# A change to a kernel

A Trainium2 kernel in raw Bass. Each change is traced through the code before it is run; then its result is given, and at the end why.

## The inputs

From the reference program:

~~~python
D_MODEL = 1024
BATCH = 1
SEQ = 512
DEPTH = 2
CHUNK = 64
EPS = 1e-6
HEAD_DIM = 64
ATTN_WIDTH = D_MODEL // 2
ATTN_HEADS = ATTN_WIDTH // HEAD_DIM
ROPE_DIM = HEAD_DIM // 4
ROPE_THETA = 500000.0
IDX_HEADS = 4
IDX_DIM = 64
IDX_SCALE = (IDX_DIM ** -0.5) * (IDX_HEADS ** -0.5)
TOPK_MAX = 256
QBLOCK = 64
CONV_WIDTH = D_MODEL // 2
CONV_GROUPS = 8
CONV_K = 3
N_BRANCH = 2
MLP_HIDDEN = 4 * D_MODEL
PROJ_SIZES = (ATTN_WIDTH, ATTN_WIDTH, ATTN_WIDTH, IDX_HEADS * IDX_DIM, IDX_DIM, IDX_HEADS,
              CONV_WIDTH, CONV_WIDTH, CONV_WIDTH, N_BRANCH * D_MODEL)
IN_COLS = sum(PROJ_SIZES)
DEPTH_2 = 1
ATTN_WIDTH_2 = D_MODEL // 2
ATTN_HEAD_DIM = 64
N_ATTN_HEADS = ATTN_WIDTH_2 // ATTN_HEAD_DIM
MLSTM_WIDTH = D_MODEL - ATTN_WIDTH_2
N_MLSTM_HEADS = 4
MLSTM_HEAD_DIM = MLSTM_WIDTH // N_MLSTM_HEADS
MLSTM_CHUNK = 64
CONV_WIDTH_2 = 4
DILATED_PATTERNS = ((128, 1), (512, 4), (2048, 16))
ATTN_BLOCK = 128
ATTN_SCALE = ATTN_HEAD_DIM ** -0.5
N_MOD = 6
def setup_inputs(seed=0):
    out = dict(first_inputs(seed))
    for name, value in second_inputs(seed + 1).items():
        if name != "x":
            out[name + "_2"] = value
    return out
def setup_inputs(seed=0):
    import zlib
    import numpy as np
    out = dict(_drawn_inputs(seed))
    spreads = {}
    factors = {'g_mix_2': 5.21,
     'b_conv_2': 64.0,
     'b_igate_2': 64.0,
     'q_norm_g_2': 8.0,
     'k_norm_g_2': 8.0,
     'mlstm_norm_g_2': 22.047,
     'g_ffn_2': 11.193}
    for name, (base, spread) in spreads.items():
        noise = np.random.default_rng([zlib.crc32(name.encode()), seed]).standard_normal(out[name].shape)
        drawn = base * np.exp(spread * noise) if base else spread * noise
        out[name] = __import__('jax').numpy.asarray(drawn.astype(out[name].dtype))
    for name, factor in factors.items():
        out[name] = (out[name] * factor).astype(out[name].dtype)
    return out
~~~

## The kernel

This version passes the check below. Parts that the changes do not touch are left out, as marked.

~~~python
import numpy as np
from contextlib import ExitStack
import concourse.bass as bass
from concourse import mybir
F32 = mybir.dt.float32
F32R = mybir.dt.float32r
ALU = mybir.AluOpType
ACT = mybir.ActivationFunctionType
AX_X = mybir.AxisListType.X
P = 128
S = 512
D = 1024
KT = D // P
LAYERS = 2
HEADS, HD = 8, 64
IDX_HEADS = 4
TOPK = min(256, S // 4)
ATT = HEADS * HD
AT = ATT // P
TT = S // P
MH = 4
# ... lines 22 to 31 left out
C_QA, C_KA, C_VA, C_IF, C_QM, C_KM, C_VM, C_OG, C_OUT, C_FF = 0, 2, 4, 6, 7, 9, 11, 13, 15, 19
HEAD2_SLOT = 2 * C_IF
SECOND_BLOCKS = C_FF + sum(n + 4 for n in FF_TILES)
BLOCKS = LAYERS * LAYER_BLOCKS + SECOND_BLOCKS
def first_tile(j):
    return 2 * j + 2 * min(max(j - B_YCONV, 0), 2) + 2 * min(max(j - B_YATT, 0), 2)
LAYER_TILES = first_tile(LAYER_BLOCKS)
# ... lines 39 to 48 stand in the diff
    0, 8, 16, 24, 32, 64, 65, 66, 70, 118, 126, 127, 128, 136)
def nth(layer, per_layer, k, step=1):
    return layer * (per_layer * step) + k * step + step
def two_blocks(nc, weights, ada, consts, rope, tri_bias, mult_bias, tri_mask, layer_params, params, x_in, selectors, out):
    with ExitStack() as ctx:
        def sb(name, shape, dt=F32, scope=ctx):
            return scope.enter_context(nc.sbuf_tensor(name, shape, dt))
        x = sb("x", [P, KT, S])
        a_hi = sb("a_hi", [P, KT, S], F32R)
        a_lo = sb("a_lo", [P, KT, S], F32R)
        w_raw = sb("w_raw", [P, 2, BLK])
        w_hi = sb("w_hi", [P, 2, BLK], F32R)
        w_lo = sb("w_lo", [P, 2, BLK], F32R)
        v = sb("v", [P, TT, ATT])
        y_hi = sb("y_hi", [P, AT, S], F32R)
        y_lo = sb("y_lo", [P, AT, S], F32R)
        yc = sb("yc", [P, KT, S])
# ... lines 66 to 72 stand in the diff
        lp = sb("lp", [P, LP_N])
        sp = sb("sp", [P, SP_N])
        mod = sb("mod", [P, 48])
        gs = sb("gs", [P, 2 * KT])
        cs = sb("cs", [P, KT])
        iw = sb("iw", [P, TT, IDX_HEADS])
        top = sb("top", [P, 3, 8])
        peak = sb("peak", [P, 4 * TT])
        nudge = sb("nudge", [P, 1])
        acol = sb("acol", [P, 2, TT, MH])
        qcol = sb("qcol", [P, 3, 32])
        mcol = sb("mcol", [P, 4, MH, TT])
        mt = sb("mt", [P, S])
        one = ExitStack()
        q = sb("q", [P, AT, S], F32, one)
        k = sb("k", [P, AT, S], F32, one)
        iq = sb("iq", [P, 2, S], F32, one)
        ik = sb("ik", [P, 1, S], F32, one)
        pr = sb("pr", [P, TRI[TT]], F32, one)
        pt = sb("pt", [P, TRT[TT]], F32, one)
        one.close()
        two = ExitStack()
        b_hi = sb("b_hi", [P, KT, S], F32R, two)
        b_lo = sb("b_lo", [P, KT, S], F32R, two)
        two.close()
        one.enter_context(nc.sbuf_tensor("region_1", [P, 2 * KT * S], F32))
        ctx.enter_context(one)
        ps = [ctx.enter_context(nc.psum_tensor(f"ps{b}", [P, S], F32)) for b in range(8)]
        def sem(name):
            return ctx.enter_context(nc.semaphore(name))
# ... lines 103 to 109 left out
        bank_free = [sem(f"bank_free{b}") for b in range(4)]
# ... lines 111 to 115 left out
        sq_used = sem("sq_used")
        sq_summed = sem("sq_summed")
        ss_done = sem("ss_done")
        ms_ready = sem("ms_ready")
        root_ready = sem("root_ready")
# ... lines 121 to 129 stand in the diff
        cy_ready = sem("cy_ready")
        cy_hi = sem("cy_hi")
        cy_split = sem("cy_split")
        gate_ready = sem("gate_ready")
        gate_tanh = sem("gate_tanh")
# ... lines 135 to 202 left out
        rot_m, ident, ones, half = (kc[:, c:c + P] for c in (K_ROT, K_ID, K_ONES, K_HALF))
        acc = yc[:, KT - 1, :]
        nms, nroot, ntmp = g[:, 2, :], g[:, 3, :], g[:, 6, :]
        ada_w = v
        ada_p = yc[:, 0:4, :].rearrange("p a b -> p (a b)")
        ada_s = yc[:, 4, 0:256]
# ... lines 209 to 219 stand in the diff
        def _(sync):
            sync.dma_start(w_raw[:, 0, :], weights[0]).then_inc(w_loaded[0], 16)
            for e in range(2):
                sync.dma_start(x[:, 4 * e:4 * e + 4, :], x_in[4 * e * P:4 * (e + 1) * P].rearrange("(n p) t -> p n t", p=P)
# ... lines 224 to 237 left out
        def _(pool):
# ... lines 239 to 247 left out
        def _(pe):
# ... lines 249 to 257 left out
            def tile(L, t, s, deep, c0, hi, lo, m=P, depth=None, ready=None):
                pe.wait_ge(bank_free[t % 4], nth(L, LAYER_TILES // 4, t // 4))
                product(ps[t % 4][0:m, :], s, deep, depth or deep, c0, m,
                        lambda kt: hi[:, kt, :], lambda kt: lo[:, kt, :], ready)
# ... lines 262 to 271 left out
            def token_tile(L, t, s, parts, c0, n):
                pe.wait_ge(bank_free[t % 4], nth(L, LAYER_TILES // 4, t // 4))
                for tt, col in parts:
                    o = ps[t % 4][:, col:col + n]
                    for kt in range(KT):
                        ah, al = (m[:, kt, tt * P:(tt + 1) * P] for m in (a_hi, a_lo))
                        wh, wl = wcols(w_hi, s, KT, kt, c0, n), wcols(w_lo, s, KT, kt, c0, n)
                        nc.tensor.matmul(o, ah, wh, start=kt == 0, stop=False)
                        nc.tensor.matmul(o, ah, wl, start=False, stop=False)
                        last = nc.tensor.matmul(o, al, wh, start=False, stop=kt == KT - 1)
                last.then_inc(tile_done, 1)
            def sum_squares(L, which):
                pe.wait_ge(sq_summed, nth(L, 2, which if which < 2 else 1))
                for tt in range(TT):
                    last = nc.tensor.matmul(ps[6][:, tt:tt + 1], acc[:, tt * P:(tt + 1) * P], ones[:, 0:1],
                                            start=True, stop=True)
                last.then_inc(ss_done, 1)
            def turn_rms(L, which):
                pe.wait_ge(rms_spread, nth(L, 2, which))
                for tt in range(TT):
                    last = nc.tensor.transpose(ps[6][:, tt * P:(tt + 1) * P], g[:, 2, tt * P:(tt + 1) * P], ident)
                last.then_inc(rms_turned, 1)
            def scores(L, h):
                rows = slice(HD * (h % 2), HD * (h % 2) + HD)
# ... lines 296 to 299 left out
            def transposes(L, h):
                pe.wait_ge(probs_ready, nth(L, HEADS, h))
                for j in range(TT):
                    for i in range(j, TT):
                        last = nc.tensor.transpose(key_bank[j][:, (i - j) * P:(i - j + 1) * P],
                                                   pr[:, TRI[i] + j * P:TRI[i] + (j + 1) * P], ident)
                last.then_inc(probs_turned, 1)
            def values(L, h):
# ... lines 308 to 310 left out
                rows = slice(HD * (h % 2), HD * (h % 2) + HD)
                for j in range(TT):
                    last = nc.tensor.matmul(ps[7][rows, j * P:], v[:, j, h * HD:(h + 1) * HD],
                                            pt[:, TRT[j]:TRT[j + 1]], start=j == 0, stop=j == TT - 1)
                last.then_inc(head_done, 1)
            def beside(L, s):
                if s == 0:
# ... lines 318 to 335 stand in the diff
                    for i in range(1, TT):
                        last = nc.tensor.matmul(query_bank[i], iq[rows, h // 2, i * P:(i + 1) * P],
                                                ik[rows, 0, 0:(i + 1) * P], start=True, stop=True)
                    last.then_inc(logits_done, 1)
                h, part = divmod(s - HEAD_SLOT, 2)
                if part == 1 and 0 <= h < HEADS:
                    transposes(L, h)
                if part == 0 and 1 <= h <= HEADS:
                    if h == 1:
                        pe.wait_ge(v_ready, nth(L, 1, 0))
# ... lines 346 to 352 stand in the diff
                for j in range(B_MLP):
                    s, t = j % 2, first_tile(j)
                    pe.wait_ge(w_lo_ready, nth(L, LAYER_BLOCKS, j))
# ... lines 356 to 362 stand in the diff
                            token_tile(L, t + u, s, [(2 * u, 0), (2 * u + 1, 256)], 0, 256)
                            beside(L, t + u)
                    elif B_YCONV <= j < B_G1 or B_YATT <= j < B_MIX:
                        if j == B_YCONV:
                            pe.wait_ge(cy_split, nth(L, AT, AT - 1))
                        if j == B_YATT:
                            pe.wait_ge(y_split, nth(L, AT, AT - 1))
                        for u in range(4):
                            tile(L, t + u, s, AT, u * P, y_hi, y_lo)
                            if u % 2 and j < B_G1:
                                beside(L, 2 * j + u // 2)
                    else:
                        src = (b_hi, b_lo) if j >= B_MIX else (a_hi, a_lo)
                        if j == B_IQ:
                            for u in range(2):
                                pe.wait_ge(bank_free[u], nth(L, LAYER_TILES // 4, 0))
# ... lines 379 to 391 left out
                def chunk(c, first):
                    for b in range(8):
                        pe.wait_ge(w_lo_ready, nth(L, LAYER_BLOCKS, c * 8 + (B_MLP + b)))
                        if first and b == 0:
                            for u in range(2):
                                pe.wait_ge(bank_free[u], nth(L, LAYER_TILES // 4, first_tile(B_MLP) // 4))
                            tile_pair((ps[0][:, :], ps[1][:, :]), 0, (a_hi, a_lo),
# ... lines 399 to 401 left out
                        for u in range(2):
                            n = 2 * b + u
                            pe.wait_ge(bank_free[n % 4], nth(L, LAYER_TILES // 4, c * 4 + (first_tile(B_MLP) + n) // 4))
                            src = (a_hi, a_lo) if b < 4 else (b_hi, b_lo)
# ... lines 406 to 427 left out
            pe.wait_ge(rms_ready, nth(L, 2, 0))
# ... lines 429 to 435 left out
            def start_pair(t, s, base):
                for u in range(2):
                    pe.wait_ge(bank_free[(t + u) % 4], nth(L, LAYER_TILES // 4, (t + u) // 4))
                tile_pair((ps[t % 4][:, :], ps[t % 4 + 1][:, :]), s, (a_hi, a_lo),
                          lambda kt: pe.wait_ge(xm_split, base + kt + 1))
# ... lines 441 to 457 left out
            for j in range(C_OUT):
# ... lines 459 to 462 left out
                for u in range(2):
# ... lines 464 to 482 left out
                    if part == 0 and 0 <= h < HEADS:
                        if h == 0:
                            pe.wait_ge(qk_normed, 2 * AT)
# ... lines 486 to 493 left out
            def m_start(h):
                if h > 0:
                    pe.wait_ge(m_gap, h)
                nc.tensor.matmul(ps[7][:, :], sel[:, h * P:(h + 1) * P], row_g, start=True, stop=True).then_inc(m_bc, 1)
# ... lines 498 to 515 left out
            for b in range(4):
                pe.wait_ge(bank_free[b], nth(L, LAYER_TILES // 4, (2 * C_OUT - b + 3) // 4))
            pe.wait_ge(head_copied, nth(L, HEADS, HEADS - 1))
            pe.wait_ge(a_cols, 1)
            pe.wait_ge(mc_silu, 2 * MH)
# ... lines 521 to 539 left out
            pe.wait_ge(y_split, nth(L, AT, AT - 1))
            for kt in range(KT):
                for j in (C_OUT, C_OUT + 1) if kt >= AT else (C_OUT + 1, C_OUT):
# ... lines 543 to 546 left out
                    if kt >= AT:
                        pe.wait_ge(m_split, kt - AT + 1)
# ... lines 549 to 561 left out
            for j in range(C_OUT + 2, C_FF):
                pe.wait_ge(w_lo_ready, nth(L, LAYER_BLOCKS, j))
                for u in range(2):
                    t = 2 * j + u
                    pe.wait_ge(bank_free[t % 4], nth(L, LAYER_TILES // 4, t // 4))
# ... lines 567 to 593 left out
        def _(act):
            def w_split(L, n, at=0):
                act.wait_ge(w_loaded[n % 2], nth(L, LAYER_BLOCKS // 2, at * 4 + n // 2, 16))
                nc.scalar.activation(w_hi[:, n % 2, :], w_raw[:, n % 2, :], ACT.Copy).then_inc(w_hi_ready, 1)
            def x_parts(n, gain):
                nc.scalar.activation(a_hi[:, n, :], x[:, n, :], ACT.Copy, scale=gain).then_inc(x_hi, 1)
                nc.scalar.activation(g[:, n % 2, :], x[:, n, :], ACT.Square).then_inc(x_sq, 1)
            def root(L, which):
                act.wait_ge(ms_ready, nth(L, 2, which))
                nc.scalar.activation(rms_col[:, 8:12], rms_col[:, 4:8], ACT.Sqrt).then_inc(root_ready, 1)
# ... lines 604 to 609 left out
            def turned(L, h):
                act.wait_ge(probs_turned, nth(L, HEADS, h))
                nc.scalar.activation(pt[:, TRT[0]:TRT[1]], ps[4][:, :], ACT.Copy)
                nc.scalar.activation(pt[:, TRT[1]:TRT[2]], ps[5][:, 0:384], ACT.Copy)
                nc.scalar.activation(pt[:, TRT[3]:TRT[4]], ps[5][:, 384:512], ACT.Copy)
                nc.scalar.activation(pt[:, TRT[2]:TRT[3]], ps[6][:, 0:256], ACT.Copy)
                act.drain().then_inc(pt_ready, 1)
            def head_out(L, h):
                act.wait_ge(head_done, nth(L, HEADS, h))
                rows = slice(HD * (h % 2), HD * (h % 2) + HD)
                nc.scalar.activation(q[rows, h // 2, :], ps[7][rows, :], ACT.Copy).then_inc(head_copied, 1)
            def y_high(L, i):
                act.wait_ge(head_copied, nth(L, HEADS, 2 * i + 1))
                nc.scalar.activation(y_hi[:, i, :], q[:, i, :], ACT.Copy).then_inc(y_hi_ready, 1)
# ... lines 624 to 626 left out
            for dst, src in ((kc[:, :], consts), (cs_rope[:, :, :], rope), (bias[:, 0:P], tri_bias)):
                act.dma_start(dst, src).then_inc(setup_loaded, 16)
            w_split(0, 0)
            for n in range(KT):
                if n % 4 == 0:
                    act.wait_ge(x_loaded[n // 4], 16)
                if n >= 2:
                    act.wait_ge(sq_used, n - 1)
                x_parts(n, sp[:, SP_G0 + n:SP_G0 + n + 1])
# ... lines 636 to 647 stand in the diff
                                  ).then_inc(lp_loaded, 16)
                    root(L, 0)
                if 2 * B_V <= s < 2 * B_CONV:
                    if s == 2 * B_V:
                        act.wait_ge(rms_ready, nth(L, 2, 0))
                    col, u = (s - 2 * B_V) // 2 * 256, s % 2
                    for e in range(2):
                        last = nc.scalar.activation(v[:, 2 * u + e, col:col + 256], ps[b][:, 256 * e:256 * e + 256],
                                                    ACT.Copy, scale=rms_col[:, 2 * u + e:2 * u + e + 1])
                    last.then_inc(bank_free[b], 1)
                    if s == 2 * B_CONV - 1:
                        act.drain().then_inc(v_ready, 1)
                if 2 * B_CONV <= s < 2 * B_YCONV and (s - 2 * B_CONV) % 6 >= 4:
                    i = 2 * ((s - 2 * B_CONV) // 6) + s % 2
                    act.wait_ge(cy_ready, nth(L, AT, i))
                    nc.scalar.activation(y_hi[:, i, :], g[:, 6 + s % 2, :], ACT.Copy).then_inc(cy_hi, 1)
                h, part = divmod(s - HEAD_SLOT, 2)
# ... lines 665 to 670 left out
                if s in Y_SLOT:
                    y_high(L, Y_SLOT.index(s))
# ... lines 673 to 676 left out
            with act.Fori(0, LAYERS) as L:
                for j in range(B_MLP):
                    t0, t1 = first_tile(j), first_tile(j + 1)
                    for t in range(t0, t1):
# ... lines 681 to 685 left out
                        elif j < B_G1:
                            n = t - first_tile(B_YCONV)
                            nc.scalar.activation(yc[:, n, :], ps[t % 4][:, :], ACT.Copy
                                                 ).then_inc(bank_free[t % 4], 1)
# ... lines 690 to 693 left out
                        elif j < B_MIX:
                            n = t - first_tile(B_YATT)
                            act.wait_ge(merged_ready, nth(L, KT, n))
                            nc.scalar.activation(b_hi[:, n, :], g[:, n, :], ACT.Copy, scale=0.5).then_inc(merged_hi, 1)
# ... lines 698 to 704 left out
                def chunk(c, last):
                    for n in range(16):
# ... lines 707 to 714 left out
                        if n < 8:
                            act.wait_ge(h_ready, nth(L, 8 * CHUNKS, c * 8 + n))
                            nc.scalar.activation(b_hi[:, n, :], g[:, 6 + n % 2, :], ACT.Copy).then_inc(h_hi, 1)
# ... lines 718 to 725 left out
            for dst, src in second:
                act.dma_start(dst, src).then_inc(second_loaded, 16)
# ... lines 728 to 732 left out
            def modulated(base, shift):
                for n in range(KT):
                    act.wait_ge(xm_ready, base + n + 1)
# ... lines 736 to 744 left out
            for j in range(C_OUT):
                for u in range(2):
# ... lines 747 to 751 left out
                    if j < C_VA:
                        if t >= 2:
                            act.wait_ge(qn_ss, t - 1)
                        dst = q[:, t, :] if t < AT else k[:, t - AT, :]
                        nc.scalar.activation(dst, ps[b][:, :], ACT.Copy)
                        nc.scalar.activation(g[:, t % 2, :], ps[b][:, :], ACT.Square).then_inc(qn_sq, 1)
                        act.drain().then_inc(bank_free[b], 1)
                    if t in (AT, 2 * AT):
                        act.wait_ge(qn_ms, t // AT)
                        nc.scalar.activation(qcol[:, 1, :], qcol[:, 0, :], ACT.Sqrt).then_inc(qn_root, 1)
                    if C_VA <= j < C_IF or C_VM <= j < C_OG:
                        first = C_VA if j < C_IF else C_VM
                        dst, col = (v, mv)[first == C_VM], (j - first) * 256
# ... lines 765 to 767 left out
                        last.then_inc(bank_free[b], 1)
# ... lines 769 to 782 left out
                    if C_OG <= j:
                        i = t - 2 * C_OG
                        nc.scalar.activation(og[i], ps[b][:, :], ACT.Tanh, scale=0.5).then_inc(bank_free[b], 1)
                        if i == MH - 1:
                            act.drain().then_inc(og_ready, 1)
                    if t == 2 * C_IF + 1:
# ... lines 789 to 793 left out
                        nc.scalar.activation(row_e, row_e, ACT.Ln, bias=1.0).then_inc(f_log, 1)
# ... lines 795 to 801 left out
            act.wait_ge(mc_silu, 2 * MH)
            nc.scalar.activation(row_e, row_b, ACT.Exp, scale=-1.0).then_inc(m_exp, 1)
            def m_high(h):
                act.wait_ge(m_out, h + 1)
                nc.scalar.activation(a_hi[:, h, :], g[:, 4 + h, :], ACT.Copy, scale=0.5).then_inc(m_hi, 1)
# ... lines 807 to 830 left out
            for nt in FF_TILES:
                for b in range(nt + 4):
                    for u in range(2):
# ... lines 834 to 836 left out
                        if b < nt and b % 2 == 0:
# ... lines 838 to 842 left out
                            act.drain().then_inc(bank_free[(2 * j + u) % 4], 1)
                        elif b < nt:
                            n = hid + b - 1 + u
                            act.wait_ge(h_ready, nth(L, 8 * CHUNKS, n))
                            nc.scalar.activation(b_hi[:, n - hid, :], g[:, 6 + u, :], ACT.Copy).then_inc(h_hi, 1)
# ... lines 848 to 850 left out
        def _(dve):
            def tt(out_, a, b_, op):
                return nc.vector.tensor_tensor(out_, a, b_, op)
            def take(L, t, out_, scale):
                dve.wait_ge(tile_done, nth(L, LAYER_TILES, t))
                tt(out_, ps[t % 4][:, :], scale, ALU.mult).then_inc(bank_free[t % 4], 1)
# ... lines 857 to 868 left out
            def norm(L, which):
# ... lines 870 to 875 left out
                nc.vector.tensor_copy(g[:, 2, :].rearrange("p (t c) -> p t c", t=TT),
                                      rms_col[:, 0:TT].unsqueeze(2).to_broadcast([P, TT, P])).then_inc(rms_spread, 1)
                dve.wait_ge(rms_turned, nth(L, 2, which))
                nc.vector.tensor_copy(rms[:, :], ps[6][:, :]).then_inc(rms_ready, 1)
# ... lines 880 to 894 left out
            for b in range(4):
                nc.vector.memset(top[:, 0, b:b + 1], 0.0).then_inc(bank_free[b], 1)
# ... lines 897 to 915 left out
            def mask_scores(L, h, scale):
                dve.wait_ge(scores_done, nth(L, HEADS, h))
                nc.vector.memset(nudge[:, :], 0.0)
                for i in range(TT):
                    nc.vector.tensor_tensor_reduce(out=pr[:, TRI[i]:TRI[i + 1]], in0=query_bank[i],
                                                   in1=bias[:, TRI[i]:TRI[i + 1]], scale=scale, scalar=-3.0e38,
                                                   op0=ALU.add, op1=ALU.max, accum_out=peak[:, i:i + 1])
# ... lines 923 to 932 left out
            def y_low(L, i):
                dve.wait_ge(y_hi_ready, nth(L, AT, i))
                tt(y_lo[:, i, :], q[:, i, :], f32(y_hi[:, i, :]), ALU.subtract).then_inc(y_split, 1)
            def gate_finish(L, i):
# ... lines 937 to 939 left out
                nc.vector.scalar_tensor_tensor(yc[:, i, :], g[:, i, :], 1.0, yc[:, i, :], ALU.add, ALU.mult)
                dve.drain()
            def convolve(L, s):
# ... lines 943 to 945 left out
                if kind == 0:
                    take(L, s, first, rms[:, :])
                elif kind == 1:
                    take(L, s, second, rms[:, :])
# ... lines 950 to 954 left out
                    for back in (1, 2):
                        dve.drain()
                        nc.vector.scalar_tensor_tensor(second[:, back:], first[:, 0:S - back], w[2 - back],
                                                       second[:, back:], ALU.mult, ALU.add)
                    dve.drain()
                else:
                    take(L, s, first, rms[:, :])
                    dve.drain()
                    tt(first, first, second, ALU.mult).then_inc(cy_ready, 1)
                    dve.wait_ge(cy_hi, nth(L, AT, i))
                    tt(y_lo[:, i, :], first, f32(y_hi[:, i, :]), ALU.subtract).then_inc(cy_split, 1)
                    dve.drain()
# ... lines 967 to 992 stand in the diff
                    dve.wait_ge(logits_done, nth(L, IDX_HEADS, h))
                    for i in range(1, TT):
                        to = (bias if h == 0 else pr)[:, TRI[i]:TRI[i + 1]]
                        last = nc.vector.tensor_scalar(to, query_bank[i], 0.0, iw[:, i, h:h + 1], ALU.max, ALU.mult)
                    last.then_inc(logits_used, 1)
                    dve.drain()
                    if h > 0:
                        tt(bias[:, TRI[1]:], bias[:, TRI[1]:], pr[:, TRI[1]:], ALU.add)
                        dve.drain()
                    if h == IDX_HEADS - 1:
# ... lines 1003 to 1005 left out
                if TOPK_SLOT <= s < TOPK_SLOT + TOPK // 8:
                    rows = [bias[:, TRI[i]:TRI[i + 1]] for i in range(1, TT)]
                    for i, row in enumerate(rows):
                        nc.vector.max(top[:, i, :], row)
                    dve.drain()
                    for i, row in enumerate(rows):
                        nc.vector.match_replace(row, top[:, i, :], row, TAKEN)
                    dve.drain()
                    if s == TOPK_SLOT + TOPK // 8 - 1:
                        left = bias[:, TRI[1]:]
                        nc.vector.tensor_scalar(left, left, 0.5 * (TAKEN + OUTSIDE), NEG, ALU.is_gt, ALU.mult)
                        dve.drain()
# ... lines 1018 to 1023 stand in the diff
                    mask_scores(L, h, HD ** -0.5)
                if 2 * B_G1 <= s < 2 * B_YATT:
                    i = s - 2 * B_G1
                    if 0 < i <= KT:
                        gate_finish(L, i - 1)
                    dve.wait_ge(tile_done, nth(L, LAYER_TILES, t))
                    tt(g[:, i % 8, :], ps[t % 4][:, :], rms[:, :], ALU.mult).then_inc(bank_free[t % 4], 1)
# ... lines 1031 to 1033 left out
                if s in Y_SLOT:
                    y_low(L, Y_SLOT.index(s))
            with dve.Fori(0, LAYERS) as L:
# ... lines 1037 to 1044 left out
                for n in range(KT):
# ... lines 1046 to 1048 left out
                    nc.vector.scalar_tensor_tensor(g[:, n, :], g[:, n, :], 1.0, ps[t % 4][:, :], ALU.add, ALU.mult
                                                   ).then_inc(bank_free[t % 4], 1)
                    dve.drain()
                    tt(g[:, n, :], g[:, n, :], yc[:, n, :], ALU.add).then_inc(merged_ready, 1)
# ... lines 1053 to 1055 left out
                def x_add(t, n, done):
                    last = tt(x[:, n, :], x[:, n, :], ps[t % 4][:, :], ALU.add)
                    last.then_inc(bank_free[t % 4], 1)
# ... lines 1059 to 1068 left out
                def chunk(c, last_chunk):
# ... lines 1070 to 1073 left out
                    for n in range(8):
                        dve.wait_ge(tile_done, nth(L, LAYER_TILES, c * 16 + (first_tile(B_MLP) + n)))
                        t = g[:, 4 + n % 2, :]
                        tt(t, ps[n % 4][:, :], rms[:, :], ALU.mult).then_inc(bank_free[n % 4], 1)
# ... lines 1078 to 1083 left out
                    for n in range(8, 16):
# ... lines 1085 to 1089 left out
                        if n % 2 == 0 and p < 3:
# ... lines 1091 to 1098 left out
                            nc.vector.tensor_reduce(out=ada_s, in_=ada_p.rearrange("p (k n) -> p n k", k=KT),
                                                    axis=AX_X, op=ALU.add).then_inc(ada_summed, 1)
# ... lines 1101 to 1120 left out
            def modulated(base, e, shift):
                def xm_low(n):
                    dve.wait_ge(xm_hi, base + n + 1)
                    nc.vector.scalar_tensor_tensor(a_lo[:, n, :], g[:, 4 + n % 2, :], mod[:, shift + n:shift + n + 1],
                                                   f32(a_hi[:, n, :]), ALU.add, ALU.subtract).then_inc(xm_split, 1)
                    dve.drain()
                for n in range(KT):
                    nc.vector.scalar_tensor_tensor(g[:, 4 + n % 2, :], x[:, n, :], gs[:, e * KT + n:e * KT + n + 1],
                                                   rms[:, :], ALU.mult, ALU.mult).then_inc(xm_ready, 1)
# ... lines 1130 to 1133 left out
            def qk_columns(e):
                dve.wait_ge(qn_ss, AT * (e + 1))
                nc.vector.tensor_scalar(qcol[:, 0, :], ps[6][:, 0:32], 1.0 / HD, EPS, ALU.mult, ALU.add).then_inc(qn_ms, 1)
# ... lines 1137 to 1143 left out
            def qk_norm(r):
                dst, gain = (q[:, r, :], SP_QG) if r < AT else (k[:, r - AT, :], SP_KG)
# ... lines 1146 to 1148 left out
            for j in range(C_OUT):
                for u in range(2):
# ... lines 1151 to 1159 left out
                    if j == C_IF:
                        dve.wait_ge(tile_done, nth(L, LAYER_TILES, t))
                        row, col = (row_b, SP_BF) if u else (row_a, SP_BI)
                        nc.vector.tensor_scalar(row, ps[b][0:MH, :], sp[0:MH, col:col + 1], None, ALU.add
                                                ).then_inc(bank_free[b], 1)
                        dve.drain().then_inc(f_ready, 1) if u else dve.drain()
                    if t == 2 * C_IF + 2:
# ... lines 1167 to 1177 left out
                        tt(row_b, row_b, row_g, ALU.add).then_inc(m_rows, 1)
# ... lines 1179 to 1183 left out
                    if C_QM <= j < C_VM:
# ... lines 1185 to 1193 left out
                        last.then_inc(bank_free[b], 1)
# ... lines 1195 to 1197 left out
                    if C_QM <= j < C_VM:
                        dve.wait_ge(mc_tanh, i + 1)
                        dst = mq[:, i, :] if i < MH else mk[:, i - MH, :]
# ... lines 1201 to 1215 left out
            def m_finish(h):
# ... lines 1217 to 1221 left out
                nc.vector.scalar_tensor_tensor(num, og[h], 1.0, num, ALU.add, ALU.mult).then_inc(m_out, 1)
# ... lines 1223 to 1241 left out
            dve.wait_ge(m_ss, MH)
# ... lines 1243 to 1250 left out
            nc.vector.scalar_tensor_tensor(ms, m_cols[:, :, 1, :], 1.0 / P, den, ALU.mult, ALU.add).then_inc(m_ms, 1)
# ... lines 1252 to 1254 left out
            for h in range(MH):
                nc.vector.tensor_copy(k[:, h, :].rearrange("p (t c) -> p t c", t=TT),
                                      mcol[:, 3, h, :].unsqueeze(2).to_broadcast([P, TT, P])).then_inc(m_spread, 1)
            for h in range(MH):
                m_finish(h)
            for n in range(KT):
                t = 2 * C_OUT + n
                dve.wait_ge(tile_done, nth(L, LAYER_TILES, t))
                nc.vector.scalar_tensor_tensor(x[:, n, :], ps[t % 4][:, :], mod[:, 2 * KT + n:2 * KT + n + 1],
                                               x[:, n, :], ALU.mult, ALU.add).then_inc(bank_free[t % 4], 1)
# ... lines 1265 to 1271 left out
            for nt in FF_TILES:
# ... lines 1273 to 1276 left out
                for b in range(nt):
                    if b % 2:
                        for u in range(2):
# ... lines 1280 to 1282 left out
                            tt(g[:, 6 + u, :], ps[t % 4][:, :], g[:, 4 + u, :], ALU.mult).then_inc(bank_free[t % 4], 1)
# ... lines 1284 to 1288 left out
                for n in range(KT):
                    t = 2 * j + n
                    dve.wait_ge(tile_done, nth(L, LAYER_TILES, t))
                    last = nc.vector.scalar_tensor_tensor(x[:, n, :], ps[t % 4][:, :],
                                                          mod[:, 5 * KT + n:5 * KT + n + 1], x[:, n, :],
                                                          ALU.mult, ALU.add)
                    last.then_inc(bank_free[t % 4], 1)
                    if nt == FF_TILES[-1]:
                        dve.drain().then_inc(x_final, 1)
                j += 4
                hid += nt
def rope_constants():
# ... lines 1301 to 1320 stand in the diff
    return m
def key_biases():
    t = np.arange(P)
    near = np.where(t[None, :] < (t[:, None] // 64 + 1) * 64, 0.0, NEG).astype(np.float32)
    many = np.zeros((P, TRI[TT]), np.float32)
    for i in range(TT):
        rel = (i * P + t[:, None]) - np.arange((i + 1) * P)[None, :]
        n = sum(((rel >= 0) & (rel % d == 0) & (rel <= w)).astype(np.float32) for w, d in ((128, 1), (512, 4), (2048, 16)))
        many[:, TRI[i]:TRI[i + 1]] = np.where(n > 0, 8.0 * np.log(np.maximum(n, 1.0)), NEG)
    return near, many
def kernel(**inputs):
    import concourse.bacc as bacc
    from concourse.bass_utils import run_bass_kernel_spmd
    a = {n: np.asarray(v) for n, v in inputs.items()}
    def blocks(w):
# ... lines 1336 to 1338 left out
        full = np.zeros((max(depth, 512) if depth == 512 else 1024, n * wide), w.dtype)
# ... lines 1340 to 1342 left out
    for l in range(LAYERS):
        w = a["w_in"][l]
        cut = np.split(w, np.cumsum([512, 512, 512, 256, 64, 4, 512, 512, 512, 1024]), axis=1)
        wq, wk, wv, wiq, wik, wiw, wb, wc, wh, wg0, wg1 = cut
        parts += [blocks(wiq), blocks(np.concatenate([wik, wik, wiw], axis=1)), blocks(wq), blocks(wk), blocks(wv)]
# ... lines 1348 to 1358 left out
    at = 0
    for nt in FF_TILES:
        for i in range(0, nt, 2):
            parts += [blocks(a[m][0][:, at + P * i:at + P * i + 256]) for m in ("w_gate_2", "w_up_2")]
        parts += [blocks(a["w_down_2"][0][at:at + P * nt])]
        at += P * nt
    weights = np.concatenate(parts)
# ... lines 1366 to 1368 left out
    layer_params = np.stack([np.concatenate(
        [cols(a["norm_mlp"][l])] + [cols(a["conv_w"][l][t]) for t in range(3)]
        + [cols(a["norm_mix"][l + 1] if l + 1 < LAYERS else a["norm_final"])], axis=1) for l in range(LAYERS)])
    def rows4(vec):
        full = np.zeros((P, 1), vec.dtype)
        full[:MH, 0] = vec
        return full
    params = np.concatenate(
        [cols(a["g_mix_2"][0]), cols(a["g_ffn_2"][0]), cols(a["norm_final"]), cols(a["b_conv_2"][0])]
        + [cols(a["w_conv_2"][0][t]) for t in range(4)]
        + [np.tile(a["q_norm_g_2"][0], 2)[:, None], np.tile(a["k_norm_g_2"][0], 2)[:, None],
# ... lines 1380 to 1406 left out
~~~

## The check

Each version is built for the chip and then run in the instruction-level simulator with its race detector on. The run must end, and the outputs must be finite and agree with the reference within bounds. A version can fail by a data race, a semaphore race, a deadlock, NaN or inf, wrong values, a read of memory that it has not written, or a refusal by the build. The simulator fills memory that was never written with NaN and refuses most reads of bytes that still belong to an earlier tile.

## Change 1, to the kernel above

~~~diff
--- before.py
+++ after.py
@@ -39,10 +39,13 @@
 TRI = [0, 128, 384, 768, 1280]
 TRT = [0, 512, 896, 1152, 1280]
 ROPE_SLOT = [0, 1, 2, 4, 5, 6, 7, 8, 9, 10, 11]
-LOGIT_SLOT = 5
-TOPK_SLOT = 9
-HEAD_SLOT = 29
-Y_SLOT = [33, 37, 41, 45]
+ROPE_GROUPS = ((0, 3), (3, 7), (7, 11))
+ROTARY = HD // 4
+ROPES = len(ROPE_SLOT)
+LOGIT_SLOT = 6
+TOPK_SLOT = 10
+HEAD_SLOT = 30
+Y_SLOT = [34, 38, 42, 46]
 K_ROT, K_ID, K_ONES, K_HALF, K_N = 0, 128, 256, 384, 512
 LP_GMLP, LP_CONV, LP_GNEXT, LP_N = 0, 8, 20, 28
 SP_GMIX, SP_GFFN, SP_GFIN, SP_BCONV, SP_WCONV, SP_QG, SP_KG, SP_MG, SP_BADA, SP_C, SP_BI, SP_BF, SP_G0, SP_N = (
@@ -66,7 +69,8 @@
         g = sb("g", [P, KT, S])
         bias = sb("bias", [P, TRI[TT]])
         cs_rope = sb("cs_rope", [P, 2, S])
-        cs_tok = sb("cs_tok", [P, 2, S])
+        mrows = sb("mrows", [MH, 2, S])
+        iw_rows = sb("iw_rows", [IDX_HEADS, S])
         kc = sb("kc", [P, K_N])
         rms = sb("rms", [P, S])
         rms_col = sb("rms_col", [P, 3 * TT])
@@ -121,9 +125,13 @@
         rms_spread = sem("rms_spread")
         rms_turned = sem("rms_turned")
         rms_ready = sem("rms_ready")
-        raw_ready = sem("raw_ready")
+        qk_ready = sem("qk_ready")
+        rope_gathered = sem("rope_gathered")
         rot_done = sem("rot_done")
+        rope_turned = sem("rope_turned")
         roped = sem("roped")
+        iw_ready = sem("iw_ready")
+        iw_turned = sem("iw_turned")
         logits_done = sem("logits_done")
         logits_used = sem("logits_used")
         v_ready = sem("v_ready")
@@ -209,11 +217,17 @@
         mq, mk, mv = yc[:, 4:8, :], g[:, 0:4, :], yc[:, 0:4, :]
         og = [iq[:, 0, :], iq[:, 1, :], ik[:, 0, :], cs_rope[:, 0, :]]
         tri = cs_rope[:, 1, 0:P]
-        sel = cs_tok[0:MH, 0, :]
-        row_a, row_b, row_e, row_g = g[0:MH, 6, :], g[0:MH, 7, :], cs_tok[0:MH, 1, :], rms[0:MH, :]
+        sel = mrows[:, 0, :]
+        row_a, row_b, row_e, row_g = g[0:MH, 6, :], g[0:MH, 7, :], mrows[:, 1, :], rms[0:MH, :]
         key_bank = (ps[4][:, :], ps[5][:, 0:384], ps[6][:, 0:256], ps[5][:, 384:512])
         query_bank = (ps[5][:, 384:512], ps[6][:, 0:256], ps[5][:, 0:384], ps[4][:, :])
         m_cols = ps[3][:, 0:2 * MH * TT].rearrange("p (h e t) -> p h e t", h=MH, e=2)
+        rope_tiles = [iq[:, 0, :], iq[:, 1, :], ik[:, 0, :], *(q[:, i, :] for i in range(AT)), *(k[:, i, :] for i in range(AT))]
+        rope_group = [g[:, 4, :], g[:, 5, :], g[:, 6, :]]
+        def rotary(r, e):
+            group = [r < end for _, end in ROPE_GROUPS].index(True)
+            at = ROTARY * (2 * (r - ROPE_GROUPS[group][0]) + e)
+            return rope_tiles[r][HD * e:HD * e + ROTARY, :], rope_group[group][at:at + ROTARY, :]
         def f32(ap):
             return ap.bitcast(F32)
         @block.sync
@@ -318,18 +332,26 @@
                     sum_squares(L, 0)
                 if s == 2:
                     turn_rms(L, 0)
-                for r, rs in enumerate(ROPE_SLOT):
-                    if s == rs + 1:
-                        pe.wait_ge(raw_ready, nth(L, 11, r))
-                        if r > 0:
-                            pe.wait_ge(roped, nth(L, 11, r - 1))
-                        nc.tensor.matmul(ps[7][:, :], rot_m, g[:, 4 + r % 2, :], start=True, stop=True
+                for group, (r0, r1) in enumerate(ROPE_GROUPS):
+                    if s == ROPE_SLOT[r1 - 1] + 2:
+                        n = 2 * ROTARY * (r1 - r0)
+                        if s == 4:
+                            pe.wait_ge(iw_ready, nth(L, 1, 0))
+                            pe.wait_ge(rms_ready, nth(L, 2, 0))
+                        pe.wait_ge(rope_gathered, nth(L, ROPES, r1 - 1, 32))
+                        if group > 0:
+                            pe.wait_ge(rope_turned, nth(L, len(ROPE_GROUPS), group - 1))
+                        nc.tensor.matmul(ps[7][0:n, :], rot_m[0:n, 0:n], rope_group[group][0:n, :], start=True, stop=True
                                          ).then_inc(rot_done, 1)
+                if s == 4:
+                    for i in range(TT):
+                        last = nc.tensor.transpose(ps[6][:, IDX_HEADS * i:IDX_HEADS * (i + 1)],
+                                                   iw_rows[:, i * P:(i + 1) * P], ident[0:IDX_HEADS, 0:IDX_HEADS])
+                    last.then_inc(iw_turned, 1)
                 if LOGIT_SLOT <= s < LOGIT_SLOT + IDX_HEADS:
                     h = s - LOGIT_SLOT
                     if h == 0:
-                        pe.wait_ge(roped, nth(L, 11, 2))
-                        pe.wait_ge(rms_ready, nth(L, 2, 0))
+                        pe.wait_ge(roped, nth(L, ROPES, 2, 32))
                     else:
                         pe.wait_ge(logits_used, nth(L, IDX_HEADS, h - 1))
                     rows = slice(64 * (h % 2), 64 * (h % 2) + 64)
@@ -346,7 +368,7 @@
                     values(L, h - 1)
                 if part == 0 and 0 <= h < HEADS:
                     if h == 0:
-                        pe.wait_ge(roped, nth(L, 11, 10))
+                        pe.wait_ge(roped, nth(L, ROPES, ROPES - 1, 32))
                         pe.wait_ge(logits_used, nth(L, IDX_HEADS, IDX_HEADS - 1))
                     scores(L, h)
             with pe.Fori(0, LAYERS) as L:
@@ -356,7 +378,7 @@
                     if j == B_IK:
                         tile(L, t, s, KT, 0, a_hi, a_lo)
                         beside(L, t)
-                        token_tile(L, t + 1, s, [(tt, IDX_HEADS * tt) for tt in range(TT)], P, IDX_HEADS)
+                        tile(L, t + 1, s, KT, P, a_hi, a_lo, m=IDX_HEADS)
                         beside(L, t + 1)
                     elif B_V <= j < B_CONV:
                         for u in range(2):
@@ -636,12 +658,19 @@
             w_split(0, 1)
             def beside(L, s, t):
                 b = t % 4
-                if s in ROPE_SLOT:
-                    r = ROPE_SLOT.index(s)
-                    if r >= 2:
-                        act.wait_ge(roped, nth(L, 11, r - 2))
-                    nc.scalar.activation(g[:, 4 + r % 2, :], ps[b][:, :], ACT.Copy).then_inc(raw_ready, 1)
-                    act.drain().then_inc(bank_free[b], 1)
+                if s - 1 in ROPE_SLOT:
+                    r = ROPE_SLOT.index(s - 1)
+                    act.wait_ge(qk_ready, nth(L, ROPES, r))
+                    for e in range(2):
+                        in_tile, in_group = rotary(r, e)
+                        act.dma_start(in_group, in_tile).then_inc(rope_gathered, 16)
+                for group, (r0, r1) in enumerate(ROPE_GROUPS):
+                    if s == ROPE_SLOT[r1 - 1] + 3:
+                        act.wait_ge(rope_turned, nth(L, len(ROPE_GROUPS), group))
+                        for r in range(r0, r1):
+                            for e in range(2):
+                                in_tile, in_group = rotary(r, e)
+                                act.dma_start(in_tile, in_group).then_inc(roped, 16)
                 if s == 0:
                     act.wait_ge(x_split, nth(L, 2 * KT, KT - 1))
                     act.dma_start(lp[:, :], layer_params[bass.ds(L, 1)].rearrange("a p n -> p (a n)")
@@ -967,26 +996,27 @@
             def beside(L, s, t):
                 if s == 0:
                     norm(L, 0)
-                    for e in range(2):
-                        tt(cs_tok[:, e, :], cs_rope[:, e, :], rms[:, :], ALU.mult)
-                    dve.drain()
-                for r, rs in enumerate(ROPE_SLOT):
-                    if s == rs + 1:
-                        dst = (iq[:, 0, :], iq[:, 1, :], ik[:, 0, :], *(q[:, i, :] for i in range(4)),
-                               *(k[:, i, :] for i in range(4)))[r]
-                        dve.wait_ge(raw_ready, nth(L, 11, r))
-                        tt(dst, g[:, 4 + r % 2, :], cs_tok[:, 0, :], ALU.mult)
-                        dve.wait_ge(rot_done, nth(L, 11, r))
-                        tt(g[:, 7, :], ps[7][:, :], cs_tok[:, 1, :], ALU.mult)
+                if s == 5:
+                    dve.wait_ge(iw_turned, nth(L, 1, 0))
+                    nc.vector.tensor_copy(iw[:, :, :].rearrange("p a b -> p (a b)"), ps[6][:, 0:TT * IDX_HEADS])
+                for group, (r0, r1) in enumerate(ROPE_GROUPS):
+                    if s == ROPE_SLOT[r1 - 1] + 3:
+                        n = 2 * ROTARY * (r1 - r0)
+                        plain, swapped = rope_group[group][0:n, :], g[0:n, 7, :]
+                        dve.wait_ge(rot_done, nth(L, len(ROPE_GROUPS), group))
+                        tt(plain, plain, cs_rope[0:n, 0, :], ALU.mult)
+                        tt(swapped, ps[7][0:n, :], cs_rope[0:n, 1, :], ALU.mult)
                         dve.drain()
-                        tt(dst, dst, g[:, 7, :], ALU.add).then_inc(roped, 1)
+                        tt(plain, plain, swapped, ALU.add).then_inc(rope_turned, 1)
+                if s in ROPE_SLOT:
+                    r = ROPE_SLOT.index(s)
+                    take(L, s, rope_tiles[r], rms[:, :])
+                    dve.drain().then_inc(qk_ready, 1)
                 if s == 3:
                     dve.wait_ge(tile_done, nth(L, LAYER_TILES, 3))
-                    for i in range(TT):
-                        last = nc.vector.tensor_scalar(iw[:, i, :], ps[3][:, IDX_HEADS * i:IDX_HEADS * (i + 1)],
-                                                       rms_col[:, i:i + 1], (64 ** -0.5) * (IDX_HEADS ** -0.5),
-                                                       ALU.mult, ALU.mult)
-                    last.then_inc(bank_free[3], 1)
+                    nc.vector.scalar_tensor_tensor(iw_rows[:, :], ps[3][0:IDX_HEADS, :], (64 ** -0.5) * (IDX_HEADS ** -0.5),
+                                                   rms[0:IDX_HEADS, :], ALU.mult, ALU.mult).then_inc(bank_free[3], 1)
+                    dve.drain().then_inc(iw_ready, 1)
                 if LOGIT_SLOT <= s < LOGIT_SLOT + IDX_HEADS:
                     h = s - LOGIT_SLOT
                     dve.drain()
@@ -1018,6 +1048,7 @@
                 if 2 * B_CONV <= s < 2 * B_YCONV:
                     if s == 2 * B_CONV:
                         dve.wait_ge(lp_loaded, nth(L, 1, 0, 16))
+                        dve.wait_ge(roped, nth(L, ROPES, ROPES - 1, 32))
                     convolve(L, s)
                 h, part = divmod(s - HEAD_SLOT, 2)
                 if part == 0 and 0 <= h < HEADS:
@@ -1301,20 +1332,19 @@
     half = HD // 8
     inv = (1.0 / (np.float32(500000.0) ** (np.arange(0, 2 * half, 2, dtype=np.float32) / np.float32(2 * half)))).astype(np.float32)
     ang = np.arange(S, dtype=np.float32)[:, None] * inv[None, :]
-    c, s = np.ones((P, 2, S), np.float32), None
-    c[:, 1, :] = 0.0
+    c = np.zeros((P, 2, S), np.float32)
     for f in range(P):
-        if f % HD < 2 * half:
-            c[f, 0, :] = np.cos(ang[:, f % half])
-            c[f, 1, :] = np.sin(ang[:, f % half])
+        c[f, 0, :] = np.cos(ang[:, f % half])
+        c[f, 1, :] = np.sin(ang[:, f % half])
     return c
 def constant_matrices():
-    half = HD // 8
+    half = ROTARY // 2
     m = np.zeros((P, K_N), np.float32)
-    for base in (0, HD):
+    for base in range(0, P, ROTARY):
         for i in range(half):
             m[base + half + i, K_ROT + base + i] = -1.0
             m[base + i, K_ROT + base + half + i] = 1.0
+    for base in (0, HD):
         m[base:base + HD, K_HALF + base:K_HALF + base + HD] = 1.0
     m[:, K_ID:K_ID + P] = np.eye(P, dtype=np.float32)
     m[:, K_ONES:K_ONES + P] = 1.0
~~~

### Trace

1. Hunks in order.
 - Constants: three `ROPE_GROUPS`, `ROTARY` 16, `ROPES` 11; logit, top-k, head and Y slots move one later.
 - Buffers: `cs_tok` [128,2,512] goes; `mrows` [4,2,512] and `iw_rows` [4,512] come.
 - Semaphores: `raw_ready` goes; `qk_ready`, `rope_gathered`, `rope_turned`, `iw_ready`, `iw_turned` come.
 - Names: `sel` and `row_e` move to `mrows`; `rope_tiles`, `rope_group` (`g` 4, 5, 6), `rotary`.
 - TensorE: one rotation matmul per group into `ps[7]`, four transposes into `ps[6]`, logits wait on `roped`, and the index weights are computed as a 4-row tile in `ps[3]`.
 - ScalarE queue: gather DMAs and return DMAs of 16-row pieces.
 - VectorE: `take` into the rope tiles, the rotation per group, `iw_rows`, the copy to `iw`, and a new wait before `convolve`.
 - Host: cosine and sine on all 128 rows; the rotation matrix has eight 16-row blocks.

2. Space. Growth is 2 KiB per partition. In KiB: x, a_hi, a_lo 48; the three w buffers 48 if BLK is 2048 (256 columns by 1024 rows over 128 partitions); v 8; y 16; yc 16; g 16; bias 5; cs_rope 4; mrows 4; iw_rows 2; kc 2; rms 2; mt 2; region_1 32. That is 205 KiB, 209920 bytes. Small tensors: 48+112+544+192+64+32+64+96+64+4+128+384+256 = 1988. Total 211908, against about 208 KiB. It fits by about 1 KiB, as far as the printed sizes show.

3. Operand legality. Group sizes are n = 96, 128, 128 rows. `rot_m[0:n, 0:n]` and `rope_group[group][0:n, :]` start at partition 0, as does `ps[7][0:n, :]`. The 16-row pieces start at odd multiples of 16, but only DMAs touch them. The transposes take [4,128] with a 4x4 identity to [128,4] in fp32. VectorE reads at most one PSUM tensor in each new instruction. Nothing is refused here.

4. Values. `take` multiplies the whole tile by `rms`, so the pass-through rows are scaled once. Rows `HD*e` to `HD*e+16` are gathered, rotated with angle index `f % 8`, and returned. The matrix puts -1 at (base+8+i, base+i) and +1 at (base+i, base+8+i), as before per head. Index weights get the same scale and `rms`, then are turned per 128 tokens. The arithmetic matches.

5. `ps[6]` at slots 2 to 6. `turn_rms` writes it at slot 2 and VectorE copies it out before `rms_ready`. TensorE at s=4 enters the group branch (ROPE_SLOT[2]+2 = 4) and waits `pe.wait_ge(rms_ready, nth(L, 2, 0))` before the four transposes. VectorE copies `iw` at s=5, then drains before `rope_turned`; ScalarE issues the returns after that, and TensorE's logits at s=6 wait for `roped` 96. So the bank is free when `query_bank[1]` overwrites it.

6. Deadlock over the first group? TensorE at s=4 needs `iw_ready` (VectorE s=3, tile 3 done) and the gathers of r = 0..2 (ScalarE slots 1, 2, 3, needing `qk_ready` from VectorE slots 0, 1, 2). VectorE blocks on `rot_done` only at s=5. ScalarE blocks on `rope_turned` at s=5, after issuing r=3. No cycle appears.

7. `rope_gathered` value by value, L=0. Each r adds two DMAs of 16. TensorE waits `nth(0, 11, 2, 32)` = 96 for group 0, `nth(0, 11, 6, 32)` = 224 for group 1, and 352 for group 2. Can a DMA of a later group be in flight while TensorE still waits for 96? The gather of r=3 is issued at ScalarE slot 5 (`s - 1 in ROPE_SLOT`, ROPE_SLOT[3] = 4). In `beside` this precedes the branch `act.wait_ge(rope_turned, ...)` at the same slot 5. Its only printed wait is `qk_ready` 4.

8. What `qk_ready` 4 needs: VectorE at s=4 takes tile 4. TensorE issues tile 4 before its `beside(L, 4)`, so tile 4 finishes without the 96 wait. At s=3 VectorE waits only for tile 3, and at s=4 no group branch fires (the first is s=5). ScalarE's slot 4 issues nothing for a rope (3 is not in ROPE_SLOT). So r=3's two DMAs can be issued while any of the six gathers for r=0..2 is unfinished. Their 32 increments go to the same semaphore.

9. Does the queue order save it? All eight DMAs are issued from ScalarE. The Trainium skill's DMA page says completion is not FIFO per issuing engine, and that with two DMAs in flight on one semaphore a wait can be filled by the later one's increments; it asks for one semaphore per in-flight slot. Four finished gathers plus r=3's pair give 96 with one r of group 0 still landing. TensorE would then read rows of `g[:, 4, :]` still being written.

10. Group 1 repeats this. TensorE waits for 224 at s=9 (7+2). r=7 (slot 8) is gathered at ScalarE slot 9, ahead of the slot-10 `rope_turned` wait, after `qk_ready` 8 from VectorE slot 8, whose tile precedes the wait. Its increments can also meet 224. Group 2 waits for everything in the layer, 352, so nothing later mixes in.

11. `roped` by the same test. The wait is 96 at TensorE s=6. Group 1's returns are issued at ScalarE slot 10 after `rope_turned` 2, which needs `rot_done` 2 from TensorE s=9, after the s=6 wait. These increments are ordered behind the wait; group 2's returns likewise follow. The 352 waits take the full count, so `roped` is clean.

12. Remaining reuse. `convolve` reuses `g` 4 to 7, and VectorE waits for all of `roped` at `2 * B_CONV` first. `plain` is overwritten only after `rot_done`, so the matmul's read is finished. `ps[7]` for the next group waits for `rope_turned`. The last-layer `cs_rope` read precedes ScalarE's slot-14 returns, and the second-block loads are issued later. These hold.

13. Weighing. Space is tight but fits; shapes, values and PSUM reuse close. The open fault is `rope_gathered`: the waits for 96 and 224 can be met by increments of r=3 and r=7, which nothing orders behind them. It is an ambiguity of the semaphore itself, with the data race on `g[:, 4, :]` as its consequence. It bites the data only on some completion orders, but the ambiguity is there in each layer. The forecast is a semaphore race, first at TensorE's wait for group 0.

Verdict before the run: it fails with a semaphore race (chance of passing: 23 in 100).

### Result

The version failed with a semaphore race.

~~~text
SemaphoreRace: Activation (I-6762) increments semaphore 127:rope_gathered from 224 to 240 and is not ordered after PE (I-10735)'s wait for it >= 224, which can be met by Activation (I-6732) (incremented it to 144), Activation (I-6733) (incremented it to 160), Activation (I-6742) (incremented it to 176), Activation (I-6743) (incremented it to 192), Activation (I-6750) (incremented it to 208), Activation (I-6751) (incremented it to 224) and also by Activation (I-6733) (incremented it to 160), Activation (I-6742) (incremented it to 176), Activation (I-6743) (incremented it to 192), Activation (I-6750) (incremented it to 208), Activation (I-6751) (incremented it to 224) and this update: on hardware the wait may pass after either.
~~~

## Trying a fix

Step 10 found this: the wait for 224 is TensorE's for group 1, and the update from 224 to 240 is the first gather of r=7. The repair must order each later group's first gather behind the previous group's wait, which `rot_done` proves; r=3 gets it too.

~~~diff
--- before.py
+++ after.py
@@ -662,4 +662,7 @@
                     r = ROPE_SLOT.index(s - 1)
                     act.wait_ge(qk_ready, nth(L, ROPES, r))
+                    for group, (r0, _) in enumerate(ROPE_GROUPS):
+                        if group > 0 and r == r0:
+                            act.wait_ge(rot_done, nth(L, len(ROPE_GROUPS), group - 1))
                     for e in range(2):
                         in_tile, in_group = rotary(r, e)
~~~

ScalarE now holds r=3 and r=7 until the earlier group's matmul, itself issued after TensorE's wait, has completed. The new waits stand at slots 5 and 9; the matmuls at slots 4 and 9 need only earlier gathers and VectorE work, so no cycle appears in the printed code. No memory is added. The remaining risk is a second fault that the race hid, perhaps in left-out lines; a pass is more likely. Chance of passing: 80 in 100.

The patched version passed the check.

The pass confirms that the race reported at 224 is gone; the patched version was not run on a chip. The patch cures the fault and gives up overlap: the gathers of r=7 now wait for group 1's matmul. The same wait for r=3 is not proven needed, since no run tested it alone. The forecast's "need only earlier gathers and VectorE work" is false: the slot-9 matmul also follows TensorE's slot-6 wait for ScalarE's returns through `roped`. The try's "must order" is too strict: a semaphore of its own for each group would also keep the increments of r=7 out of the count for 224.

## Why change 1 failed

When DMAs increment one semaphore and a wait takes a partial count, an increment that the wait does not count is safe only if ordered after the wait or after the increments it counts; the DMA page of the Trainium skill denies the second order between DMAs of one issuing engine, and the message shows that the first gather of r=7 lacks the first. Before the change `raw_ready` rose by one with each ScalarE activation, in engine order, so no later increment could stand in. A chip could be harmed: TensorE could read rows of `g[:, 5, :]` before they land (not run).

The trace in hindsight. Step 10 holds the reported race. Step 13, "first at TensorE's wait for group 0", is false: the message names the 224 wait. Step 8's claim that r=3 can run ahead of the 96 wait is unsupported: the lines before ScalarE's `beside` are left out, and a tile wait there for slot 5 would likely order r=3 behind it, while slot 9's would not order r=7. Step 9 rests on the same guess, and so does the part of step 13 about the wait for 96 and `g[:, 4, :]`, where the reported race puts `g[:, 5, :]` at risk; the sum in step 9, 64 + 32 = 96, is right. Step 3, "start at odd multiples of 16", is false: `ROTARY * (2 * (r - ROPE_GROUPS[group][0]) + e)` also gives 0, 32, 64 and 96. The pass settles, for the simulator, space, operands and values, whose lines the patched version keeps.

To carry over. When DMAs of several groups increment one semaphore and a wait takes a partial count, check whether a DMA that the wait does not count can be issued before that wait passes and before the counted DMAs are known to have landed, comparing slots group by group.
